# A change to a kernel

A Trainium2 kernel in raw Bass. Each change is traced through the code before it is run; then its result is given, and at the end why.

## The inputs

From the reference program:

~~~python
D_MODEL = 1024
BATCH = 1
SEQ = 512
DEPTH = 2
HEAD_DIM = 64
SWA_HEADS = 6
SWA_KV_HEADS = 2
SWA_GROUP = SWA_HEADS // SWA_KV_HEADS
WINDOW = 128
POOL_WINDOWS = (2, 4, 8, 16)
POOL_GROUP_DIM = 64
POOL_DIM = POOL_GROUP_DIM * len(POOL_WINDOWS)
MLA_HEADS = 6
Q_LORA = 256
KV_LORA = 128
QK_NOPE = 64
QK_ROPE = 32
V_HEAD = 64
QK_HEAD = QK_NOPE + QK_ROPE
ROPE_THETA = 10000.0
Q_BLOCK = 128
N_BUCKETS = 32
MAX_DISTANCE = 128
SWA_Q_DIM = SWA_HEADS * HEAD_DIM
SWA_KV_DIM = SWA_KV_HEADS * HEAD_DIM
MLA_OUT_DIM = MLA_HEADS * V_HEAD
IN_SPLITS = (SWA_Q_DIM, SWA_KV_DIM, SWA_KV_DIM, POOL_DIM, Q_LORA, KV_LORA, QK_ROPE)
IN_DIM = sum(IN_SPLITS)
MIX_DIM = SWA_Q_DIM + POOL_DIM + MLA_OUT_DIM
D_FF = -(-8 * D_MODEL // (3 * 256)) * 256
EPS = 1e-6
CHUNK = 64
MEM_LEN = 256
N_MIXERS = 2
N_A = (DEPTH + 1) // 2
N_B = DEPTH // 2
D_LRU = D_MODEL // 2
LRU_BLOCKS = 8
LRU_BLK = D_LRU // LRU_BLOCKS
CONV_WIDTH = 4
LRU_C = 8.0
FOX_HEADS = 8
FOX_HD = 64
XA_HEADS = 4
XA_HD = 128
def setup_inputs(seed=0):
    out = dict(first_inputs(seed))
    for name, value in second_inputs(seed + 1).items():
        if name != "x":
            out[name + "_2"] = value
    return out
def setup_inputs(seed=0):
    import zlib
    import numpy as np
    out = dict(_drawn_inputs(seed))
    spreads = {}
    factors = {'attn_norm': 3.745,
     'swa_q_gain': 8.0,
     'swa_k_gain': 8.0,
     'swa_sinks': 64.0,
     'pool_scale': 4.257,
     'mla_q_a_gain': 8.0,
     'mla_kv_a_gain': 8.0,
     'mla_q_nope_gain': 8.0,
     'mla_q_rope_gain': 8.0,
     'mla_k_nope_gain': 8.0,
     'mla_k_rope_gain': 8.0,
     'ffn_norm': 2.681,
     'norm_mix_2': 2.982,
     'norm_mem_2': 8.0,
     'xa_q_gain_2': 8.0,
     'xa_k_gain_2': 8.0,
     'b_rgate_2': 26.231,
     'b_igate_2': 27.16,
     'fox_q_gain_2': 22.379,
     'fox_k_gain_2': 24.426,
     'norm_mlp_2': 3.879,
     'conv_b_2': 3.029}
    for name, (base, spread) in spreads.items():
        noise = np.random.default_rng([zlib.crc32(name.encode()), seed]).standard_normal(out[name].shape)
        drawn = base * np.exp(spread * noise) if base else spread * noise
        out[name] = __import__('jax').numpy.asarray(drawn.astype(out[name].dtype))
    for name, factor in factors.items():
        out[name] = (out[name] * factor).astype(out[name].dtype)
    return out
~~~

## The kernel

This version passes the check below. Parts that the changes do not touch are left out, as marked.

~~~python
from contextlib import ExitStack
import numpy as np
import concourse.bass as bass
from concourse import mybir
F32 = mybir.dt.float32
F32R = mybir.dt.float32r
I32 = mybir.dt.int32
ALU = mybir.AluOpType
ACT = mybir.ActivationFunctionType
AX_X = mybir.AxisListType.X
P = 128
D = 1024
T = 512
# ... lines 14 to 71 left out
C_IDENT, C_ONES, C_MASKT, C_MASKQ, C_GATHER, C_SPREAD = 0, 128, 256, 384, 512, 768
N_SPREAD = 10
# ... lines 74 to 93 left out
class Banks:
# ... lines 95 to 99 left out
    def filled(self, b, u=0):
        return self.r[b].at(u + 1)
    def emptied(self, b, u=0):
        return self.f[b].at(u + 1)
    def empties(self, b, u=0):
        return Emptying(self.f[b], u)
    def close(self, uses):
        for b, n in uses.items():
# ... lines 108 to 110 left out
    before = [c.n for c in kept]
# ... lines 112 to 121 left out
    for c, s, k in zip(kept, start, per):
        c.n, c.i, c.per = s + k * (times - 1), None, 0
USES_IN_A = {0: 6, 1: 6, 2: 6, 3: 6, 4: 1, 5: 1, 6: 2, 7: 2}
USES_IN_R = {0: 7, 1: 7, 2: 7, 3: 7, 4: 1, 5: 1, 6: 2, 7: 2}
USES_IN_F = {0: 8, 1: 7, 2: 7, 3: 7, 4: 2, 5: 2, 6: 2, 7: 2}
EARLY_IN = {6: 2, 7: 2}
def late(uses):
    return {b: n for b, n in uses.items() if b < 6}
class Mixer:
    def __init__(self, kind, name, heads, per_unit, rows, scale, tile0, place, kidx, after=None):
        self.kind, self.name, self.heads, self.per_unit = kind, name, heads, per_unit
# ... lines 133 to 138 stand in the diff
        return h // self.per_unit
    def slot(self, u):
        return (u + (self.name == "mla")) % 2
    def starts(self, h):
        u = self.unit(h) + 2
        return u if h < self.heads and h % self.per_unit == self.per_unit - 1 and u < self.units else None
    def kslot(self, u):
        return 0 if self.name == "swa" else u % 2
    def half(self, h):
        return h % 2 if self.per_unit == 2 else 0
    def key_blocks(self):
        return 2 if self.name == "xa" else TB
    def nkeys(self):
        return M_MEM if self.name == "xa" else T
    def vrow(self, h):
# ... lines 154 to 161 stand in the diff
        two = 2 if self.kind == "causal" else 1
        h = self.heads
# ... lines 164 to 169 stand in the diff
    def late(self):
        return {b: n for b, n in self.uses().items() if b < 6}
    def kuses(self):
        return {"swa": 3, "mla": self.heads + 1, "fox": self.units, "xa": self.units}[self.name]
SWA = Mixer("band", "swa", 6, 2, 64, 1.0, 0, 0, None)
MLA = Mixer("causal", "mla", 6, 1, 96, MLA_SCALE, 5, 1, 6, SWA)
FOX = Mixer("causal", "fox", 8, 2, 64, 1.0, 0, 0, 4)
XA = Mixer("full", "xa", 4, 1, 128, XA_SCALE, 4, 1, 0)
XA_F = Mixer("full", "xa", 4, 1, 128, XA_SCALE, 4, 1, 0, FOX)
ROTATE_AT = 2
def heads_of(seq):
    return [(m, hd) for m in seq for hd in range(m.heads)]
def begins(seq):
    at, first = {}, 0
    for i, m in enumerate(seq):
        if i:
            at[first - 2], at[first - 1] = (m, 0), (m, 1)
        for hd in range(m.heads):
            if m.starts(hd):
                at[first + hd] = (m, m.starts(hd))
        first += m.heads
    return at
def build(nc, a):
    with ExitStack() as ctx:
        def sem(name):
            return ctx.enter_context(nc.semaphore(name))
        X_AT, H_AT, A_AT = 0, 16384, 49152
# ... lines 197 to 223 left out
        ones = keep("ones", [P])
# ... lines 225 to 247 left out
        key_pairs = {"swa": [[key[0], key[1]]], "mla": [[key_mla[0]], [key_mla[1]]], "xa": [[key[0]], [key[1]]],
# ... lines 249 to 251 left out
        def key_parts(m, u):
# ... lines 253 to 255 left out
            rows = slice(0, 64) if m.name == "mla" else slice(0, P)
# ... lines 257 to 264 left out
        pts = {"swa": (pt0, pt1_a), "mla": (pt0, pt1_a), "fox": (pt0, pt1_f), "xa": (pt0, pt0b)}
        dg1_mla = view("dg1_mla", A_AT + 32768 + 45056, [TB, P], F32R)
        dgs = {"swa": (dg0, dg1_swa), "mla": (dg0, dg1_mla), "fox": (dg0, dg1), "xa": (dg0, dg1)}
        rt = view("rt", H_AT + 26624, [T])
        es = view("es", H_AT + 28672, [T])
        ts = view("ts", H_AT + 30720, [T])
        pt_sum = [ts[:, :], nt[:, 2, :]]
# ... lines 272 to 325 left out
        ps = [ctx.enter_context(nc.psum_tensor(f"ps{b}", [P, T], F32)) for b in range(8)]
# ... lines 327 to 332 left out
        ready = [sem(f"ready{b}") for b in range(8)]
        free = [sem(f"free{b}") for b in range(8)]
# ... lines 335 to 341 left out
        dve_step, act_step = sem("dve_step"), sem("act_step")
# ... lines 343 to 361 left out
        den_ready, recip_ready = sem("den_ready"), sem("recip_ready")
        mixed_ready = sem("mixed_ready")
# ... lines 364 to 389 left out
        def _(sp):
# ... lines 391 to 395 left out
            def weights(arr, n, nblk, first=0):
                nonlocal g
                slot0 = g % 2
                def one(c, s):
# ... lines 400 to 403 left out
                    src = arr[c] if isinstance(c, int) else arr[bass.ds(c, 1)].rearrange("a p n -> (a p) n")
                    sp.dma_start(raw[s][:, 0:nblk * P], src).then_inc(raw_full[s], 16)
# ... lines 406 to 423 left out
            def bias_loads():
                sp.wait_ge(ready[1], bk.filled(1, 4))
# ... lines 426 to 497 left out
        def _(pool):
# ... lines 499 to 504 left out
            def split(s, nblk, first=False, slot_done=None, early=False):
                full[s].n += 16
                pool.wait_ge(raw_full[s], full[s].at())
                if slot_done is not None:
                    pool.wait_ge(ready[slot_done[0]], bk.filled(*slot_done))
# ... lines 510 to 512 left out
                pool.sem_inc(awake, 1)
# ... lines 514 to 561 left out
            def tt(out, in0, in1, op):
                pool.tensor_tensor(out, in0, in1, op).then_inc(hi_done, 1)
                pool.wait_ge(hi_done, hi.up())
            def tsc(out, in0, scale=1.0):
                pool.tensor_scalar(out, in0, scale, 1.0, ALU.mult, ALU.mult).then_inc(hi_done, 1)
                pool.wait_ge(hi_done, hi.up())
            def windows(l):
# ... lines 569 to 574 left out
                for j in range(2):
# ... lines 576 to 588 left out
                    pool.sem_inc(pool_ready, 1)
            def mixed(rows, k, src=None):
                if src is None:
                    src = sq[rows, mixo.n % 2, :]
# ... lines 593 to 597 left out
            def prep(m, u):
# ... lines 599 to 604 left out
                pool.sem_inc(qk_ready, 1)
            def summed(m, hd):
                if hd >= 2:
                    pool.wait_ge(ready[5], bk.filled(5, m.use(5, hd - 2)))
                for b in (2, 3):
                    pool.wait_ge(free[b], bk.emptied(b, m.use(b, hd)))
                pt = pts["xa"][hd % 2]
                pool.tensor_tensor(pt_sum[hd % 2], pt[:, 0:T], pt[:, T:2 * T], ALU.add).then_inc(sum_ready, 1)
# ... lines 613 to 674 left out
        def _(pe):
# ... lines 676 to 710 left out
            def tile(b, s, blk, n, v, wait=None, start=True, stop=True, off=0):
                for k in range(n):
# ... lines 713 to 715 left out
                    last = passes(ps[b][:, 0:hi.shape[-1]], wh[s][:, blk + k, :], wl[s][:, blk + k, :],
                                  hi, lo, start and k == 0, stop and k == n - 1)
                return last
            def lead_pair(b0, b1, s):
# ... lines 720 to 729 left out
                for j, b in enumerate((b0, b1)):
                    last = passes(ps[b][:, :], wh[s][:, 8 * j + k, :], wl[s][:, 8 * j + k, :], h[:, k, 0, :], h[:, k, 1, :],
                                  False, True)
                    last.then_inc(ready[b], 1)
            def token_major(b, s, src, tb, width, col=0):
# ... lines 735 to 737 left out
                for k in range(KT):
                    w_hi = wh[s][:, k * per:(k + 1) * per, :].rearrange("p b n -> p (b n)")
                    w_lo = wl[s][:, k * per:(k + 1) * per, :].rearrange("p b n -> p (b n)")
                    last = passes(ps[b][:, col:col + width], src[:, k, 0, cols], src[:, k, 1, cols],
# ... lines 742 to 745 left out
            def norm_sums(tokens):
                pe.wait_ge(free[7], bk.emptied(7, -1))
                pe.matmul(ps[7][:, :], ones[:, :], ssq[:, :], start=True, stop=True).then_inc(ready[7], 1)
                if tokens:
                    pe.wait_ge(free[6], bk.emptied(6, -1))
                    for b in range(TB):
                        last = pe.matmul(ps[6][:, b:b + 1], ssq[:, b * P:(b + 1) * P], ones[:, 0:1],
                                         start=True, stop=True)
                    last.then_inc(ready[6], 1)
            def gathered(kind, idx, rows, b, n, start, stop, width=T):
# ... lines 756 to 758 left out
                for q in range(TB):
                    last = pe.matmul(ps[b][32 * q:32 * q + 32, 0:w], gather[rows, kind, w0:w0 + 32],
                                     sq[rows, n % 2, q * w:(q + 1) * w], start=start, stop=stop)
                last.then_inc(ready[b] if stop else sq_used, 1)
            def done(last, tt):
                last.then_inc(ready[tt % 4], 1)
# ... lines 765 to 775 left out
            def in_a(first):
# ... lines 777 to 779 left out
                for c in range(1, 4):
                    s = chunk()
                    for j in range(2):
# ... lines 783 to 789 left out
                        if tt == 4:
                            pe.wait_ge(free[7], bk.emptied(7))
                            pe.wait_ge(sq_ready, sqr.up())
                            pe.matmul(ps[7][:, :], ones[:, :], sq[:, 0, :], start=True, stop=False).then_inc(sq_used, 1)
                            pe.wait_ge(sq_ready, sqr.up())
                            pe.matmul(ps[7][:, :], ones[:, :], sq[:, 1, :], start=False, stop=True).then_inc(ready[7], 1)
                            pe.wait_ge(free[6], bk.emptied(6))
                            pe.wait_ge(sq_ready, sqr.up())
                            pe.matmul(ps[6][:, :], ones[:, :], sq[:, 0, :], start=True, stop=True).then_inc(ready[6], 1)
# ... lines 799 to 802 left out
                for b in range(TB):
                    last = token_major(b0, s, h, b, P, col=b * P)
# ... lines 805 to 842 left out
            def mem_in(t0, n0, gu, then=None):
                pe.wait_ge(mem_ready, mr.up(KT))
                pe.wait_ge(free[7], bk.emptied(7))
                pe.matmul(ps[7][:, 0:M_MEM], ones[:, :], ssq[:, 0:M_MEM], start=True, stop=True).then_inc(ready[7], 1)
                pe.wait_ge(free[6], bk.emptied(6))
                for b in range(2):
                    last = pe.matmul(ps[6][:, b:b + 1], ssq[:, b * P:(b + 1) * P], ones[:, 0:1],
                                     start=True, stop=True)
                last.then_inc(ready[6], 1)
# ... lines 852 to 893 left out
            def in_f():
# ... lines 895 to 902 left out
                for b in range(TB):
                    last = pe.matmul(ps[5][:, b * 16:(b + 1) * 16], fc[0:16, b * P:(b + 1) * P], ident[0:16, 0:16],
                                     start=True, stop=True)
                last.then_inc(ready[5], 1)
# ... lines 907 to 930 left out
            def prep(m, u):
                spread_to(6, m.use(6, u), u, m.place)
# ... lines 933 to 935 left out
                elif m.name == "mla":
                    spread_to(7, m.use(7, 1 + u), 6 + u // 2, m.place)
                elif m.name == "fox":
                    spread_to(7, m.use(7, u), 4 + u, m.place)
                else:
                    spread_to(7, m.use(7, u), u, 1, M_MEM, slice(64, P))
            def start(m):
                pe.wait_ge(rs_ready, rsr.up(2 if m.name == "xa" else 1))
                prep(m, 0)
            def rotation():
                pe.wait_ge(rs_ready, rsr.up())
                spread_to(7, MLA.use(7, 0), 9, MLA.place)
            def attention(seq, columns, s_pool=None):
                def score_rows(m, hd, half):
# ... lines 950 to 953 left out
                    for i in (0, 1) if half == 0 else (2, 3):
                        qi = q[:, i * P:(i + 1) * P]
                        if m.kind == "causal":
                            b, n = i % 2, (i + 1) * P
                            pe.wait_ge(free[b], bk.emptied(b, m.use(b, 2 * hd + i // 2 - 1)))
# ... lines 959 to 965 left out
                        if i % 2 == 0:
                            pe.wait_ge(free[b], bk.emptied(b, m.use(b, hd - 1)))
                        if m.kind == "band":
# ... lines 969 to 971 left out
                            last = pe.matmul(ps[b][:, c0 + lo:c0 + 256], anti_r[:, :], biasq[:, sliding[hd], lo:256],
                                             start=False, stop=True)
                        else:
                            last = pe.matmul(ps[b][:, c0:c0 + 256], qi, k[:, 0:256], start=True, stop=True)
                        if i % 2:
                            last.then_inc(ready[b], 1)
                def score_columns(m, hd):
# ... lines 979 to 985 left out
                    for j in range(m.key_blocks()):
                        if m.kind == "causal":
                            b, c0, n = 2 + j % 2, 0, T - j * P
                            pe.wait_ge(free[b], bk.emptied(b, m.use(b, 2 * hd + j // 2 - 1)))
                        elif m.kind == "band":
                            b, c0, n = 2 + j // 2, (j % 2) * 256, min(256, T - j * P)
                            if j % 2 == 0:
                                pe.wait_ge(free[b], bk.emptied(b, m.use(b, hd - 1)))
                        else:
                            b, c0, n = 2 + j, 0, T
                            pe.wait_ge(free[b], bk.emptied(b, m.use(b, hd - 1)))
# ... lines 997 to 1003 left out
                        last = pe.matmul(out, neg_ones_r[:, :], maxima, start=False, stop=m.kind == "full")
                        if m.kind == "causal":
                            last = pe.matmul(ps[b][:, 0:P], ident_r[:, :], maskt_r[:, :], start=False, stop=True)
                        elif m.kind == "band":
                            pe.matmul(out, anti_r[:, :], biasth[:, sliding[hd], 0:n], start=False, stop=False)
                            last = pe.matmul(out, anti_r[:, :], biastl[:, sliding[hd], 0:n], start=False, stop=True)
                        if m.kind != "band" or j % 2:
                            last.then_inc(ready[b], 1)
                    if m.name == "swa":
                        pe.wait_ge(free[5], bk.emptied(5, hd - 1))
                        pe.matmul(ps[5][:, :], neg_ones_r[:, :], dg[:, :, :].rearrange("p b n -> p (b n)"),
                                  start=True, stop=True).then_inc(ready[5], 1)
                def weighted(m, hd):
# ... lines 1017 to 1048 stand in the diff
                    pe.wait_ge(ld_bias, bias_loaded[0])
                prep(seq[0], 1)
                score_rows(*order[0], 0)
                score_rows(*order[0], 1)
                for g in range(n + 1):
                    if g + 1 < n:
                        score_rows(*order[g + 1], 0)
                    if g in at:
                        m, u = at[g]
                        if u == 0 and m.name == "xa":
                            start(m)
                        else:
                            prep(m, u)
                    if seq[-1].name == "mla" and g == ROTATE_AT:
# ... lines 1063 to 1071 left out
                for m in seq:
                    bk.close(m.uses())
            bias_loaded = [0]
            sliding = [3 * (n % 2) + n // 2 for n in range(SWA_HEADS)]
            def out_proj(waits):
# ... lines 1077 to 1079 left out
                for c in range(N_OUT):
                    s = chunk()
                    for j in range(2):
                        pe.wait_ge(free[j], bk.emptied(j, -1))
                        for k in range(KT - 1 if c == 0 else KT):
                            if c == 0 and j == 0 and waits[k]:
                                pe.wait_ge(mixed_ready, mixr.up(waits[k]))
                            last = block(s, j, k)
                        if c:
                            last.then_inc(ready[j], 1)
# ... lines 1090 to 1112 left out
            def down_body(chunks, blocks):
                def body(i):
                    for b in range(2):
                        pe.wait_ge(free[b], bk.emptied(b, -1))
                        for c in range(chunks):
                            s = chunk()
                            last = tile(b, s, 0, blocks, act_rows, ar if isinstance(i, int) and b == 0 else None,
                                        c == 0, c == chunks - 1, c * blocks)
                        last.then_inc(ready[b], 1)
                    bk.close({0: 1, 1: 1})
                return body
            for l, kind in enumerate(layers):
                if kind == "A":
                    s_pool = in_a(l == 0)
                    bias_loaded[0] += 48
                    attention((SWA, MLA), {"swa": lambda hd, j: vos[:, j, 64 * (hd % 2):64 * (hd % 2) + P],
                                           "mla": lambda hd, j: vom[:, j, (hd // 2) * 192 + 64 * (hd % 2):][:, 0:P]},
# ... lines 1130 to 1133 left out
                else:
                    if kind == "R":
                        in_r()
                        attention((XA,), {"xa": lambda hd, j: rxv[:, j, hd * P:(hd + 1) * P]})
                    else:
                        in_f()
                        attention((FOX, XA_F), {"fox": lambda hd, j: vof[:, j, (hd // 2) * 192 + 64 * (hd % 2):][:, 0:P],
                                                "xa": lambda hd, j: fxv[:, j, hd * P:(hd + 1) * P]})
# ... lines 1142 to 1147 left out
        def _(sc):
# ... lines 1149 to 1160 left out
            def fn(out, in_, f, **kw):
                return sc.activation(out, in_, f, **kw)
            def exp_set():
                sc.preload_act_table_set("natural_log_exp_and_others")
            def stat(b, u, rows, n, scale):
# ... lines 1166 to 1168 left out
                sc.wait_ge(ready[b], bk.filled(b, u))
                fn(nt[rows, 0, 0:n], ps[b][rows, 0:n], ACT.Ln, scale=scale, bias=col("eps")[rows]).then_inc(act_step, 1)
                sc.wait_ge(act_step, step.up())
                fn(nt[rows, 1, 0:n], nt[rows, 0, 0:n], ACT.Exp, scale=-0.5).then_inc(act_step, 1)
                sc.wait_ge(act_step, step.up())
                fn(nt[rows, 2, 0:n], nt[rows, 1, 0:n], ACT.Square).then_inc(stat_y, 1)
            def prep(m, u, after=None):
                tq, tk = normed[nqk.n % 2]
                sc.wait_ge(norm_qk, nqk.up())
                if after is not None:
                    other, hd = after
                    sc.wait_ge(ready[3], bk.filled(3, other.use(3, (2 * hd + 1) if other.kind == "causal" else hd)))
                n = m.nkeys()
                last = fn(qh[m.slot(u)][:, :], tq, ACT.Copy)
                for r, (k_hi, k_lo) in key_parts(m, u):
                    last = fn(k_hi[r, 0:n], tk[r, 0:n], ACT.Copy)
                last.then_inc(hi_ready, 1)
            def square_rows(k, b, gains):
                sc.wait_ge(free[b], bk.emptied(b))
                sc.wait_ge(h_ready, hr.at(-1))
                fn(h[:, k, 0, :], x[:, k, :], ACT.Copy, scale=col(gains, k)).then_inc(h_hi_ready, 1)
                fn(sq[:, b, :], x[:, k, :], ACT.Square).then_inc(square_ready, 1)
# ... lines 1191 to 1193 left out
            for k in range(KT):
                sc.wait_ge(ld_x[k // 2], 16)
                fn(h[:, k, 0, :], x[:, k, :], ACT.Copy, scale=col("attn0", k)).then_inc(h_hi_ready, 1)
            sc.wait_ge(turns_ready, 1)
            fn(rev[:, :], ang[:, :], ACT.Sin).then_inc(sines_ready, 1)
            exp_set()
            for k in range(KT):
                fn(sq_x[:, k, :], x[:, k, :], ACT.Square).then_inc(square_ready, 1)
# ... lines 1202 to 1207 left out
            last = fn(spread[:, :, :].rearrange("p a n -> p (a n)"), cst[:, C_SPREAD:C_SPREAD + N_SPREAD * P], ACT.Copy)
            last.then_inc(consts_ready, 1)
            bk.close({4: 1, 5: 1})
            def squares(order):
# ... lines 1212 to 1220 left out
                def wait_for(n):
# ... lines 1222 to 1226 left out
                    else:
                        sc.wait_ge(ready[mk[0]], bk.filled(*mk))
                def square(n, rows, src, width=T):
                    wait_for(n)
                    fn(sq[rows, n % 2, 0:width], src, ACT.Square).then_inc(sq_ready, 1)
                return square
            full = slice(0, P)
            def in_a():
# ... lines 1235 to 1248 left out
                for b in range(TB):
                    tt = 11 + b
                    sc.wait_ge(ready[tt % 4], bk.filled(tt % 4, tt // 4))
# ... lines 1252 to 1254 left out
                for i in range(3):
                    tt = 15 + i
                    sc.wait_ge(ready[tt % 4], bk.filled(tt % 4, tt // 4))
                    square(8 + i, full, ps[tt % 4][:, :])
                    fn(kraw[:, i, :], ps[tt % 4][:, :], ACT.Copy).then_inc(free[tt % 4], 1)
                for i in range(MLA_HEADS):
# ... lines 1261 to 1263 left out
                    sc.wait_ge(ready[tt % 4], bk.filled(tt % 4, tt // 4))
# ... lines 1265 to 1267 left out
            def mem_squares(j):
                sc.wait_ge(ld_mem, 16 * mem_loads[0])
                for k in range(KT):
                    if k >= 2:
                        sc.wait_ge(mem_ready, mr.at(-1))
                    fn(sq[:, k % 2, 0:M_MEM], memx[:, k, :], ACT.Square).then_inc(square_ready, 1)
                    fn(memh[:, k, 0, :], memx[:, k, :], ACT.Copy, scale=col(f"mem{j}", k)).then_inc(h_hi_ready, 1)
                    mr.n += 1
            mem_loads = [0]
            def in_r():
# ... lines 1278 to 1292 left out
                for i in range(4):
                    fn(rg[:, i, :], rg[:, i, :], ACT.Gelu_apprx_tanh).then_inc(gelu_ready, 1)
                for j in range(4):
                    for gate, bias, dst in ((1, "ib", ru), (0, "rb", ra)):
                        tt = 16 + 2 * j + gate
                        sc.wait_ge(ready[tt % 4], bk.filled(tt % 4, tt // 4))
                        fn(dst[:, j, :], ps[tt % 4][:, :], ACT.Sigmoid, bias=col(bias, j)).then_inc(free[tt % 4], 1)
                sc.wait_ge(free[2], bk.emptied(2, 5))
                for j in range(4):
                    fn(rth[:, j, :], ra[:, j, :], ACT.Tanh, scale=csp[:, j:j + 1]).then_inc(act_step, 1)
                    step.up()
                sc.wait_ge(act_step, step.at())
                for j in range(4):
                    fn(ra[:, j, :], ra[:, j, :], ACT.Exp, scale=csn[:, j:j + 1]).then_inc(act_step, 1)
                    step.up()
                sc.wait_ge(act_step, step.at())
                prep(XA, 0)
                for j in range(4):
                    fn(rth[:, j, :], rth[:, j, :], ACT.Sqrt).then_inc(sqrt_ready, 1)
                exp_set()
                bk.close(USES_IN_R)
            def in_f():
# ... lines 1315 to 1318 left out
                fn(fa[0:16, :], fz[0:16, :], ACT.Abs).then_inc(act_step, 1)
                sc.wait_ge(act_step, step.up())
                fn(fe[0:16, :], fa[0:16, :], ACT.Exp, scale=-1.0).then_inc(act_step, 1)
                sc.wait_ge(act_step, step.up())
                fn(fa[0:16, :], fe[0:16, :], ACT.Ln, bias=col("one")[0:16]).then_inc(fl_ready, 1)
# ... lines 1324 to 1344 left out
            def attention(seq, l):
                def exponentials(m, hd):
                    pt = pts[m.name][hd % 2]
                    if m.kind == "causal":
                        for j in range(TB):
                            b, n = 2 + j % 2, T - j * P
                            sc.wait_ge(ready[b], bk.filled(b, m.use(b, 2 * hd + j // 2)))
                            bias = nck[:, j, 2 * hd:2 * hd + 1] if m.name == "fox" else 0.0
                            ins = fn(pt[:, j * T:j * T + n], ps[b][:, 0:n], ACT.Exp, scale=m.scale, bias=bias)
                            ins.then_inc(free[b], 1)
                    else:
                        for j in range(2):
                            n = 384 if m.kind == "band" and j == 1 else T
                            sc.wait_ge(ready[2 + j], bk.filled(2 + j, m.use(2 + j, hd)))
                            ins = fn(pt[:, j * T:j * T + n], ps[2 + j][:, 0:n], ACT.Exp, scale=m.scale)
                            ins.then_inc(free[2 + j], 1)
                    if m.name == "swa":
                        s = m.srow(hd)
                        sink = 3 * (hd % 2) + hd // 2
                        sc.wait_ge(ready[5], bk.filled(5, hd))
                        fn(es[s, :], ps[5][s, :], ACT.Exp, bias=col(f"sink{l}", sink)[s]).then_inc(free[5], 1)
                def reciprocal(m, hd):
                    v, s = m.vrow(hd), m.srow(hd)
                    if m.name == "swa":
# ... lines 1369 to 1380 stand in the diff
                    elif m.kind == "causal":
                        sc.wait_ge(free[0], bk.emptied(0, m.use(0, 2 * hd + half)))
                        sc.wait_ge(free[1], bk.emptied(1, m.use(1, 2 * hd + half)))
                    else:
                        sc.wait_ge(free[half], bk.emptied(half, m.use(half, hd)))
                    for i in (0, 1) if half == 0 else (2, 3):
                        ins = fn(dgs[m.name][hd % 2][:, i, :], ident[:, :], ACT.Copy, scale=mx[hd % 2][:, i:i + 1])
                    if half:
                        ins.then_inc(dg_ready, 1)
                order, at = heads_of(seq), begins(seq)
                n = len(order)
                diagonals(*order[0], 0)
# ... lines 1393 to 1405 left out
                for m in seq:
                    bk.close(m.uses())
            def rounded(k, src):
                sc.wait_ge(prod_ready, prod.up())
                dst = act[:, k, 0, :] if isinstance(k, int) else act[:, bass.ds(k, 1), 0, :].rearrange("p a t -> p (a t)")
                fn(dst, src, ACT.Copy).then_inc(act_hi_ready, 1)
            def silu_body(i):
                for s in range(2):
                    sc.wait_ge(free[2 * s], bk.emptied(2 * s))
                    fn(t[:, 2 + s, :], t[:, s, :], ACT.Silu).then_inc(silu_ready, 1)
# ... lines 1416 to 1426 left out
            for l, kind in enumerate(layers):
                if kind == "A":
                    in_a()
                    attention((SWA, MLA), l)
                    if l == 0:
                        sc.wait_ge(lam_in, 1)
                        fn(sm[:, 20:24], sm[:, 16:20], ACT.Exp, scale=-1.0).then_inc(lam_out, 1)
# ... lines 1434 to 1458 left out
        def _(dve):
# ... lines 1460 to 1484 left out
            def tt(out, in0, in1, op, sig=chain):
                dve.tensor_tensor(out, in0, in1, op).then_inc(sig.sem, 1)
                dve.wait_ge(sig.sem, sig.up())
# ... lines 1488 to 1496 left out
            def inverse_root(b, u, rows, n, scale):
                dve.wait_ge(stat_y, staty.up())
                dve.wait_ge(ready[b], bk.filled(b, u))
# ... lines 1500 to 1507 left out
            def stat(b, u, rows, n, scale, out):
                v = inverse_root(b, u, rows, n, scale)
                tt(out, v, nt[rows, 1, 0:n], ALU.mult, sdone)
                dve.sem_inc(free[b], 1)
            def head_stat(b, u, n, place, row=0):
# ... lines 1513 to 1523 left out
                dve.sem_inc(free[b], 1)
# ... lines 1525 to 1535 left out
            for b in range(8):
                dve.sem_inc(free[b], 1)
# ... lines 1538 to 1561 left out
            dve.sem_inc(ssq_ready, 1)
# ... lines 1563 to 1566 left out
            def bias_rows():
                dve.wait_ge(ld_hot, 16)
                six = slice(0, SWA_HEADS)
                for half in range(2):
                    cols = slice(384 * half, 384 * (half + 1))
                    dve.wait_ge(ready[4 + half], bk.filled(4 + half))
# ... lines 1573 to 1597 left out
            def evac(b, u, dst, rows=full, width=T):
                dve.wait_ge(ready[b], bk.filled(b, u))
                tt(dst, ps[b][rows, 0:width], rstd[rows, 0:width], ALU.mult, bk.empties(b, u))
            def in_a(l):
# ... lines 1602 to 1631 left out
                dve.wait_ge(ready[0], bk.filled(0, 2))
# ... lines 1633 to 1638 left out
                dve.sem_inc(up_ready, 1)
# ... lines 1640 to 1645 left out
                for i in range(MLA_HEADS):
                    b, u = (18 + i) % 4, (18 + i) // 4
                    dve.wait_ge(ready[b], bk.filled(b, u))
# ... lines 1649 to 1657 left out
            def pooled(l, j):
                dve.wait_ge(ready[7], bk.filled(7, 1 + j))
# ... lines 1660 to 1670 left out
            def mem_keys(t0, xk, scale):
                for i in range(4):
                    b, u = (t0 + i) % 4, (t0 + i) // 4
                    dve.wait_ge(ready[b], bk.filled(b, u))
                    tt(xk[:, i, :], ps[b][:, 0:M_MEM], scale[:, 0:M_MEM], ALU.mult, bk.empties(b, u))
            def mem_values(t0, xv, i):
                b, u = (t0 + i) % 4, (t0 + i) // 4
                dve.wait_ge(ready[b], bk.filled(b, u))
                c, mb = i // 2, i % 2
                tsc(xv[:, mb, c * 256:(c + 1) * 256], ps[b][:, 0:256], rtokm[:, mb:mb + 1], sig=bk.empties(b, u))
            def in_r(j):
# ... lines 1682 to 1685 left out
                for i in range(12):
                    dst = (ru, rg, rxq)[i // 4]
# ... lines 1688 to 1701 left out
            def recurrence(i):
# ... lines 1703 to 1710 left out
                dst = mixed_out()
# ... lines 1712 to 1718 left out
            def in_f(j):
# ... lines 1720 to 1739 left out
                for i in range(8):
                    dst = fq[:, i, :] if i < 4 else fk[:, i - 4, :]
                    evac((1 + i) % 4, (1 + i) // 4, dst)
                    mem_row(j, i)
                dve.wait_ge(ready[5], bk.filled(5))
                tsc(nck[:, :, :].rearrange("p b n -> p (b n)"), ps[5][:, 0:64], 1.0, sig=bk.empties(5, 0))
                for c in range(2):
                    for b in range(TB):
                        n = 9 + 4 * c + b
                        dve.wait_ge(ready[n % 4], bk.filled(n % 4, n // 4))
                        dst = vof[:, b, c * 384:(c + 1) * 384].rearrange("p (h a c) -> p h a c", h=2, a=3)[:, :, 0::2, :]
                        src = ps[n % 4][:, 0:256].rearrange("p (h a c) -> p h a c", h=2, a=2)
                        tsc(dst, src, rtok[:, b:b + 1], sig=bk.empties(n % 4, n // 4))
# ... lines 1753 to 1764 left out
            def prep(m, l, u):
                tq, tk = normed[nqk.n % 2]
                dve.wait_ge(ready[6], bk.filled(6, m.use(6, u)))
                if nqk.n >= 2:
                    dve.wait_ge(qk_ready, nqk.at(-1))
                if m.name == "mla":
                    tt(tq, qc[:, u, :], ps[6][:, :], ALU.mult, bk.empties(6, m.use(6, u)))
                else:
                    src, g = {"swa": (swq, f"swaq{l}"), "fox": (fq, "foxq"),
                              "xa": (rxq if layers[l] == "R" else fxq, f"xaq{l - 2}")}[m.name]
                    stt(tq, src[:, u, :], col(g), ps[6][:, :], ALU.mult, ALU.mult, bk.empties(6, m.use(6, u)))
                if m.name == "swa":
                    if u == 0:
                        dve.wait_ge(ready[7], bk.filled(7))
                        stt(tk, swk[:, :], col(f"swak{l}"), ps[7][:, :], ALU.mult, ALU.mult, bk.empties(7, 0))
                elif m.name == "mla":
                    dve.wait_ge(ready[7], bk.filled(7, m.use(7, 1 + u)))
                    r = slice(64 * (u % 2), 64 * (u % 2) + 64)
                    stt(tk[0:64, :], kraw[r, u // 2, :], col(f"mlak{l}")[r], ps[7][r, :], ALU.mult, ALU.mult,
                        bk.empties(7, m.use(7, 1 + u)))
                elif m.name == "fox":
                    dve.wait_ge(ready[7], bk.filled(7, m.use(7, u)))
                    if u == 1:
                        halves(key_pairs["fox"][1])
                    stt(tk, fk[:, u, :], col("foxk"), ps[7][:, :], ALU.mult, ALU.mult, bk.empties(7, m.use(7, u)))
                else:
                    dve.wait_ge(ready[7], bk.filled(7, m.use(7, u)))
                    xk, n = rxk if layers[l] == "R" else fxk, M_MEM
                    stt(tk[:, 0:n], xk[:, u, :], col(f"xak{l - 2}"), ps[7][:, 0:n], ALU.mult, ALU.mult,
                        bk.empties(7, m.use(7, u)))
                dve.sem_inc(norm_qk, 1)
# ... lines 1796 to 1806 left out
            def rotation(g):
                r = slice(64, P)
                if g == ROTATE_AT:
                    b, u = 7, MLA.use(7, 0)
                    dve.wait_ge(ready[b], bk.filled(b, u))
                    tt(ts[r, :], krp[r, :], ps[b][r, :], ALU.mult, bk.empties(b, u))
                both = key_mla[g - ROTATE_AT]
                split(ts[r, :], both[r, 0, :], both[r, 1, :], chain)
            def attention(seq, l):
                def maxima(m, hd, half):
                    mxs = mx[hd % 2]
                    if m.kind == "causal":
                        for i in (0, 1) if half == 0 else (2, 3):
                            b = i % 2
                            u = m.use(b, 2 * hd + i // 2)
                            dve.wait_ge(ready[b], bk.filled(b, u))
# ... lines 1823 to 1825 left out
                    dve.wait_ge(ready[b], bk.filled(b, m.use(b, hd)))
# ... lines 1827 to 1830 left out
                    else:
                        dve.tensor_reduce(mxs[:, 2 * b:2 * b + 2], ps[b][:, :].rearrange("p (a c) -> p a c", a=2),
                                          AX_X, ALU.max).then_inc(free[b], 1)
                    if m.name == "swa":
                        dve.wait_ge(free[b], bk.emptied(b, hd))
                        two_mx = mxs[:, 2 * half:2 * half + 2]
                        dve.tensor_scalar(two_mx, two_mx, col(f"sink{l}", 3 * (hd % 2) + hd // 2), None,
                                          ALU.max, ALU.bypass).then_inc(max_ready, 1)
                def out(m, hd, meanwhile):
                    v, s = m.vrow(hd), m.srow(hd)
                    if m.name == "swa":
                        dve.wait_ge(ready[4], bk.filled(4, hd))
# ... lines 1843 to 1856 stand in the diff
                prep(seq[0], l, 1)
                maxima(*order[0], 1)
                if seq[0].name == "swa":
                    head_stat(5, -1, T, 1)
                for g in range(n + 2):
                    if g + 1 < n:
                        maxima(*order[g + 1], 0)
                    if seq[-1].name == "mla" and g == n:
                        mixs.n += 2
                    def meanwhile():
                        if g in at:
                            prep(at[g][0], l, at[g][1])
                        if seq[-1].name == "mla" and g in (ROTATE_AT, ROTATE_AT + 1):
# ... lines 1870 to 1880 left out
                for m in seq:
                    bk.close(m.uses())
            def resid(gains):
# ... lines 1884 to 1886 left out
                for k in range(KT):
                    b = k % 2
                    dve.wait_ge(ready[b], bk.filled(b))
                    tt(x[:, k, :], x[:, k, :], ps[b][:, :], ALU.add, bk.empties(b))
# ... lines 1891 to 1894 left out
            def rest(k, src):
                dve.wait_ge(act_hi_ready, ahi.up())
                tt(halves_of(act, k, 1), src, halves_of(act, k, 0).bitcast(F32), ALU.subtract, actr)
            def gated_body(i):
                for s in range(2):
                    k = i * 2 + s
                    dve.wait_ge(ready[2 * s], bk.filled(2 * s))
                    tt(t[:, s, :], ps[2 * s][:, :], rstd[:, :], ALU.mult, bk.empties(2 * s))
                    dve.wait_ge(ready[2 * s + 1], bk.filled(2 * s + 1))
                    tt(nt[:, 0, :], ps[2 * s + 1][:, :], rstd[:, :], ALU.mult, bk.empties(2 * s + 1))
# ... lines 1905 to 1908 left out
            def squared_body(i):
                for b in range(4):
                    k = i * 4 + b
                    dve.wait_ge(ready[b], bk.filled(b))
                    tt(t[:, 0, :], ps[b][:, :], rstd[:, :], ALU.mult, bk.empties(b))
# ... lines 1914 to 2051 left out
def kernel(**inputs):
# ... lines 2053 to 2056 left out
    heads = [0, 3, 1, 4, 2, 5]
# ... lines 2058 to 2101 left out
~~~

## The check

Each version is built for the chip and then run in the instruction-level simulator with its race detector on. The run must end, and the outputs must be finite and agree with the reference within bounds. A version can fail by a data race, a semaphore race, a deadlock, NaN or inf, wrong values, a read of memory that it has not written, or a refusal by the build. The simulator fills memory that was never written with NaN and refuses most reads of bytes that still belong to an earlier tile.

## Change 1, to the kernel above

~~~diff
--- before.py
+++ after.py
@@ -133,6 +133,7 @@
         self.rows, self.scale, self.tile0, self.place, self.kidx = rows, scale, tile0, place, kidx
         self.units = heads // per_unit
         self.earlier = after.uses() if after else {}
+        self.last = name in ("mla", "xa")
     def use(self, b, u):
         return self.earlier.get(b, 0) + u
     def unit(self, h):
@@ -154,8 +155,14 @@
         return slice(0, P) if self.name == "xa" else slice(64 * (h % 2), 64 * (h % 2) + 64)
     def srow(self, h):
         return slice(0, P) if self.name == "xa" else slice(64 - 64 * (h % 2), P - 64 * (h % 2))
-    def sbank(self):
-        return 5 if self.name == "xa" else 4
+    def closing(self, hd):
+        return self.last and hd == self.heads - 1
+    def obank(self, hd):
+        return (6, self.use(6, self.units)) if self.closing(hd) else (4, self.use(4, hd))
+    def sbank(self, hd):
+        if self.name != "xa":
+            return self.obank(hd)
+        return (7, self.use(7, self.kuses())) if self.closing(hd) else (5, self.use(5, hd))
     def tile(self, h):
         return self.tile0 + (h if self.name == "xa" else h // 2)
     def uses(self):
@@ -164,6 +171,12 @@
         uses = {0: two * h, 1: two * h, 2: two * h, 3: two * h, 4: h, 6: self.units, 7: self.kuses()}
         if self.name in ("swa", "xa"):
             uses[5] = h
+        if self.last:
+            uses[4] -= 1
+            uses[6] += 1
+        if self.name == "xa":
+            uses[5] -= 1
+            uses[7] += 1
         return uses
     def early(self):
         return {b: n for b, n in self.uses().items() if b >= 6}
@@ -1017,32 +1030,34 @@
                     keys = m.key_blocks()
                     vcols = columns[m.name]
                     pt = pts[m.name][hd % 2]
-                    pe.wait_ge(free[4], bk.emptied(4, m.use(4, hd - 1)))
+                    b4, u4 = m.obank(hd)
+                    pe.wait_ge(free[b4], bk.emptied(b4, u4 - 1))
                     if m.kind == "causal":
                         for j in range(keys):
                             pe.wait_ge(free[2 + j % 2], bk.emptied(2 + j % 2, m.use(2 + j % 2, 2 * hd + j // 2)))
                             n = T - j * P
-                            last = pe.matmul(ps[4][:, j * P:T], vcols(hd, j), pt[:, j * T:j * T + n],
+                            last = pe.matmul(ps[b4][:, j * P:T], vcols(hd, j), pt[:, j * T:j * T + n],
                                              start=j == 0, stop=j == keys - 1)
-                        last.then_inc(ready[4], 1)
+                        last.then_inc(ready[b4], 1)
                     elif m.kind == "band":
                         for i in range(keys):
                             if i % 2 == 0:
                                 pe.wait_ge(free[2 + i // 2], bk.emptied(2 + i // 2, m.use(2 + i // 2, hd)))
-                            out = ps[4][:, i * P:(i + 1) * P]
+                            out = ps[b4][:, i * P:(i + 1) * P]
                             if i:
                                 pe.matmul(out, vcols(hd, i - 1), pt[:, (i - 1) * 256 + P:i * 256], start=True, stop=False)
                             last = pe.matmul(out, vcols(hd, i), pt[:, i * 256:i * 256 + P], start=i == 0, stop=True)
-                        last.then_inc(ready[4], 1)
+                        last.then_inc(ready[b4], 1)
                     else:
                         for j in range(m.key_blocks()):
                             pe.wait_ge(free[2 + j], bk.emptied(2 + j, m.use(2 + j, hd)))
-                            last = pe.matmul(ps[4][:, :], vcols(hd, j), pt[:, j * T:(j + 1) * T],
+                            last = pe.matmul(ps[b4][:, :], vcols(hd, j), pt[:, j * T:(j + 1) * T],
                                              start=j == 0, stop=j == keys - 1)
-                        last.then_inc(ready[4], 1)
-                        pe.wait_ge(free[5], bk.emptied(5, hd - 1))
+                        last.then_inc(ready[b4], 1)
+                        b5, u5 = m.sbank(hd)
+                        pe.wait_ge(free[b5], bk.emptied(b5, u5 - 1))
                         pe.wait_ge(sum_ready, sumr.up())
-                        pe.matmul(ps[5][:, :], ones[:, :], pt_sum[hd % 2], start=True, stop=True).then_inc(ready[5], 1)
+                        pe.matmul(ps[b5][:, :], ones[:, :], pt_sum[hd % 2], start=True, stop=True).then_inc(ready[b5], 1)
                 order, at = heads_of(seq), begins(seq)
                 n = len(order)
                 if seq[0].name == "swa":
@@ -1369,12 +1384,13 @@
                         sc.wait_ge(den_ready, den.up())
                         src = es[s, :]
                     else:
-                        b = m.sbank()
-                        sc.wait_ge(ready[b], bk.filled(b, m.use(b, hd)))
+                        b, u = m.sbank(hd)
+                        sc.wait_ge(ready[b], bk.filled(b, u))
                         src = ps[b][s, :]
-                    fn(rt[v, :], src, ACT.Ln).then_inc(act_step, 1)
+                    r = t[v, 0, :] if m.closing(hd) else rt[v, :]
+                    fn(r, src, ACT.Ln).then_inc(act_step, 1)
                     sc.wait_ge(act_step, step.up())
-                    fn(rt[v, :], rt[v, :], ACT.Exp, scale=-1.0).then_inc(recip_ready, 1)
+                    fn(r, r, ACT.Exp, scale=-1.0).then_inc(recip_ready, 1)
                 def diagonals(m, hd, half):
                     if m.name == "swa":
                         sc.wait_ge(max_ready, mxr.up())
@@ -1843,14 +1859,16 @@
                         dve.wait_ge(free[5], bk.emptied(5, hd))
                         tt(es[s, :], ps[4][s, :], es[s, :], ALU.add, den)
                     meanwhile()
-                    dve.wait_ge(ready[4], bk.filled(4, m.use(4, hd)))
+                    b, u = m.obank(hd)
+                    dve.wait_ge(ready[b], bk.filled(b, u))
                     dve.wait_ge(recip_ready, rec.up())
                     dst = mixed_out()
-                    tt(dst[v, :], ps[4][v, :], rt[v, :], ALU.mult, bk.empties(4, m.use(4, hd)))
+                    r = t[v, 0, :] if m.closing(hd) else rt[v, :]
+                    tt(dst[v, :], ps[b][v, :], r, ALU.mult, bk.empties(b, u))
                     dve.sem_inc(mix_out, 1)
                     mixo.up()
                     if m.name == "xa":
-                        dve.sem_inc(free[5], 1)
+                        dve.sem_inc(free[m.sbank(hd)[0]], 1)
                 order, at = heads_of(seq), begins(seq)
                 n = len(order)
                 maxima(*order[0], 0)
~~~

### Trace

1. Hunks in order.
 - `self.last` is true for "mla" and "xa".
 - `closing`, `obank` and `sbank(hd)` send the last head's output to bank 6 and the last xa sum to bank 7.
 - `uses()` moves one use from 4 to 6 and, for xa, one from 5 to 7.
 - PE `weighted` takes its bank and use number from those methods.
 - ACT `reciprocal` takes them too, and uses `t[v, 0, :]` instead of `rt` for the closing head.
 - DVE `out` reads the same bank and `t`, and frees 4 or 6, and 5 or 7.

2. Are the methods defined when used? `self.earlier = after.uses() if after else {}` calls the predecessor, which is already built (SWA for MLA, FOX for XA_F) and has its `last`. Both predecessors have `last` false, so their counts stay unchanged. `uses[5] -= 1` runs only for xa, which has key 5. No key is missing.

3. Numbers for SWA then MLA. SWA has 3 uses of bank 6, 6 of bank 4 and 3 of bank 7. MLA preps take bank 6 uses 3 to 8. The closing head 5 gets `use(6, 6)` = 9, and MLA `uses()[6]` = 7, so the total is 10 and uses 0 to 9 are filled. Bank 4 takes SWA 0 to 5 and MLA heads 0 to 4 as 6 to 10, which is 11 uses; `uses()` gives 6 + 5 = 11. The counts agree.

4. Bank 7 in MLA: `kuses` is 7, rotation at 3, preps at 4 to 9. MLA closing does not use it, since `sbank` returns `obank(hd)` = bank 6. SWA's 3 are the key prep at 0 and the pooled uses 1 and 2 from `filled(7, 1+j)`. Nothing is left unmatched.

5. Numbers for XA alone: 4 heads and 4 units. Bank 6 preps are 0 to 3, closing output is 4, total 5. Bank 7 preps are 0 to 3, closing sum is `use(7, 4)` = 4, total 5. Bank 4 has 3 and bank 5 has 3, for heads 0 to 2. For XA_F after FOX (8 heads, 4 units) the same numbers are shifted: bank 6 closing is 8, bank 7 closing is 8, bank 4 heads are 8 to 10, and bank 5 heads are 0 to 2 because FOX has no key 5. Each close matches.

6. Could a prep fall after the closing use in PE order? `starts` yields u = h + 2 while u < units. MLA's last prep, u = 5, is attached to head 3; XA's last, u = 3, is attached to head 1. Both sit in loop turns before the last head's weighted product. So the closing waits, `bk.emptied(6, u4 - 1)` and `bk.emptied(7, u5 - 1)`, name the last prep. DVE meets them by the `stt` or `tt` with `bk.empties(6, ...)` and `bk.empties(7, ...)`, none of which depends on the closing head. There is no cycle here.

7. Is a PSUM collision possible in bank 6 or 7? The Trainium skill's PSUM page states that two engines on one bank and quadrant at once raise an error, reads against reads included. PE's write waits for DVE's release of the last prep. For MLA, ACT's Ln reads `ps[6][s]` after `ready[6]`, and DVE reads `ps[6][v]` only after `recip_ready`, which follows Ln through `act_step`. For xa the output is in 6 and the sum in 7, and DVE again waits `recip_ready`. The next PE use, `norm_sums`, waits `free[7]` and `free[6]` at `emptied(b, -1)` after the close, so it follows the closing release. The order holds.

8. What did the removed waits on bank 4 and 5 protect? Formerly xa's sum matmul waited `free[5]` of head 2, so ACT's Ln of head 3 could not overwrite `rt` while DVE multiplied head 2 with it. Now that wait names bank 7, so ACT may run ahead of DVE's head 2 multiply. Does it touch `rt`? No: `r = t[v, 0, :] if m.closing(hd)`, and head 3 writes only `t`. In MLA, head 5 also writes `t`, so DVE's reads of `rt` by heads 3 and 4 are left alone. The hazard from running ahead is closed by that line.

9. Heads 0 to 2 of xa still use bank 5, so `emptied(5, use - 1)` still guards `rt` between them. The first, `use(5, 0) - 1` = -1, gives `at(0)`, the base; the old text had `hd - 1`, the same number.

10. Could DVE's `recip_ready` wait for head 2 be met by head 3's increment? Both increments come from ACT in queue order, and DVE waits them in order, so head 2's is first. The count serves either way.

11. `pt_sum[hd % 2]`: head 3 uses `nt[:, 2, :]`. Pool's `summed` waits `filled(5, m.use(5, hd - 2))`, at most head 1, which is still a bank 5 use. PE waits `sum_ready` before reading. Later writers of `nt` are stat steps that follow a later `ready[7]` or `ready[6]`, which PE gives after the closing matmul. Good.

12. Who else touches `t[:, 0, :]`? Printed users under the name `t` are `gated_body`, `squared_body` and `silu_body`, all FFN. The next FFN write is on DVE, after its own closing read, and that tt waits its own completion. The previous FFN's writes and ACT reads precede the residual and the next layer's inputs. ACT writes `t[v]` with Ln, waits `act_step`, then Exp reads and writes it, then DVE reads after `recip_ready`: no unwritten byte is read, since v is 64:128 for MLA head 5 and 0:128 for xa. The placement of `t` is in left-out lines, so an overlap with attention views cannot be settled; it must coexist with `h` and `act` during the FFN, so it does not lie in the H views where `rt` lies.

13. `first_mm` and columns: the closing causal product starts with j = 0 on columns 0:512 of bank 6, then adds on suffixes. The xa one starts on the whole bank. No other group is open in 6 or 7. Operands are legal: ACT and DVE may read PSUM, and only `t`, an SBUF tile, is new.

14. Release on DVE: `bk.empties(b, u)` increments `free[6]` and waits on it; `dve.sem_inc(free[m.sbank(hd)[0]], 1)` gives `free[7]` for the closing xa head, which is the one extra in `uses[7]`. The printed closes at the end of `attention` use `m.uses()`.

15. Forecast: counts match and the lost order on `rt` is made good. The riskiest new access is ACT's early write of the closing reciprocal, closed by `r = t[v, 0, :] if m.closing(hd) else rt[v, :]`. The remaining doubt is the unseen address of `t` and any unseen wait on bank 4's old last use. A pass is expected.

Verdict before the run: it passes the check (chance of passing: 77 in 100).

### Result

The version passed the check. It also gave the right result on a Trainium2 chip.

## Why change 1 passed

A near version failed with a data race:

~~~text
RaceCondition: Single-core race (core 0)
WRITE(rt_96) without proper synchronization with prior op READ(rt_96) which is DVE instruction #826, but this WRITE is only synchronized with DVE instructions through #820.
Prior Instruction I-14805 : DVE TensorTensor wait:S[mixed_ready]>=33 out=[dt.float32@sq_60_set:[[1024, 128], [1, 512]]] in=[dt.float32@ps4_set:[[512, 128], [1, 512]], dt.float32@rt_96_set:[[512, 128], [1, 512]]] op=AluOpType.mult  update:S[free4]++1
Current Instruction I-12065 : ACT Activation wait:S[ready7]>=33 out=[dt.float32@rt_96_set:[[512, 128], [1, 512]]] in=[dt.float32@ps7_set:[[512, 128], [1, 512]], 0, 1, 0] func=ActivationFunctionType.Ln  update:S[act_step]++1
~~~

From that version to this one:

~~~diff
--- before.py
+++ after.py
@@ -1388,7 +1388,8 @@
                         sc.wait_ge(ready[b], bk.filled(b, u))
                         src = ps[b][s, :]
-                    fn(rt[v, :], src, ACT.Ln).then_inc(act_step, 1)
+                    r = t[v, 0, :] if m.closing(hd) else rt[v, :]
+                    fn(r, src, ACT.Ln).then_inc(act_step, 1)
                     sc.wait_ge(act_step, step.up())
-                    fn(rt[v, :], rt[v, :], ACT.Exp, scale=-1.0).then_inc(recip_ready, 1)
+                    fn(r, r, ACT.Exp, scale=-1.0).then_inc(recip_ready, 1)
                 def diagonals(m, hd, half):
                     if m.name == "swa":
@@ -1863,5 +1864,6 @@
                     dve.wait_ge(recip_ready, rec.up())
                     dst = mixed_out()
-                    tt(dst[v, :], ps[b][v, :], rt[v, :], ALU.mult, bk.empties(b, u))
+                    r = t[v, 0, :] if m.closing(hd) else rt[v, :]
+                    tt(dst[v, :], ps[b][v, :], r, ALU.mult, bk.empties(b, u))
                     dve.sem_inc(mix_out, 1)
                     mixo.up()
~~~

The easiest place to break is ACT's `reciprocal` of the last head. In the passing kernel before the change, the xa sum matmul of head 3 waited `pe.wait_ge(free[5], bk.emptied(5, hd - 1))`. DVE gives that increment only after it has multiplied head 2 with `rt`, so ACT's next Ln could not reach `rt` early. The change moves the closing sum to bank 7 and the closing output to bank 6. Their waits now name the last prep in those banks, and nothing in them follows head 2's multiply.

The near version kept `rt` for every head. Its message names the pair: DVE #826 multiplies `ps4` by `rt_96` and increments `free4`, while the ACT Ln that waits `ready7` and reads `ps7` is ordered only after DVE #820. The rule, from the message, is that a write needs a synchronized order after the prior read on another engine. This version has the same early Ln, but `r = t[v, 0, :] if m.closing(hd) else rt[v, :]` sends it to other memory, in ACT and in DVE alike. Heads 0 to 2 of xa keep `rt` and keep the bank 5 chain. In `t`, Ln is followed by the `act_step` wait, Exp by `recip_ready`, and only then DVE reads. MLA's closing head uses the same line; the message does not test that pair.

The trace in hindsight. The forecast was right. Step 8 decided it: it found that the `free[5]` wait of head 2 was gone, that ACT may run ahead, and that `t` takes the closing write. The near version's message shows exactly that pair on xa. The recount agrees: bank 6 has 10 uses over SWA and MLA, bank 4 has 11, and the closing uses of XA_F are 8 in both bank 6 and bank 7. Step 12 rested on left-out lines: that `t` lies apart from the H views was inferred from what must coexist. The race-checked run and the chip result settle that doubt for this program, as well as the one about an unseen wait on bank 4's old last use.

To carry over. When the last trip of a loop moves to another PSUM bank, list what the old bank's free wait also ordered, such as a shared SBUF scratch that a later engine reads, and check that each such buffer has its own order or its own copy for that trip.
